# A change to a kernel

A Trainium2 kernel in Tile. Each change is traced through the code before it is run; then its result is given, and at the end why.

## The inputs

From the reference program:

~~~python
D_MODEL = 1024
BATCH = 1
SEQ = 512
DEPTH = 2
RMS_EPS = 1e-6
SSD_HEADS = 16
SSD_HEAD_DIM = 64
SSD_INNER = SSD_HEADS * SSD_HEAD_DIM
SSD_STATE = 128
SSD_GROUPS = 4
SSD_CONV = 4
SSD_CHUNK = 128
SSD_CONV_DIM = SSD_INNER + 2 * SSD_GROUPS * SSD_STATE
GLA_HEADS = 4
GLA_DK = 64
GLA_DV = 128
GLA_KEY = GLA_HEADS * GLA_DK
GLA_VAL = GLA_HEADS * GLA_DV
GLA_RANK = 16
GLA_TAU = 16.0
GLA_CHUNK = 16
ATT_PATTERNS = ((128, 1), (512, 4), (2048, 16))
ATT_GROUPS = 3
ATT_HEADS_PER_GROUP = 4
ATT_HEADS = ATT_GROUPS * ATT_HEADS_PER_GROUP
ATT_HEAD_DIM = 128
ATT_OUT = ATT_HEADS_PER_GROUP * ATT_HEAD_DIM
ATT_BLOCK = 128
ROPE_THETA = 10000.0
N_BRANCH = 3
BRANCH_WIDTHS = (SSD_INNER, GLA_VAL, ATT_OUT)
BRANCH_TOTAL = SSD_INNER + GLA_VAL + ATT_OUT
IN_WIDTHS = (SSD_INNER, SSD_CONV_DIM, SSD_HEADS, GLA_KEY, GLA_KEY, GLA_VAL, GLA_RANK, GLA_VAL,
             3 * ATT_HEADS * ATT_HEAD_DIM, N_BRANCH * D_MODEL)
IN_COLS = sum(IN_WIDTHS)
FFN_HIDDEN = 2816
FFN_CONV = 3
~~~

The reference program's inputs, by name, type and shape:

~~~text
x: float32 [1, 512, 1024]
norm1_w: float32 [2, 1024]
w_in: float32 [2, 1024, 12320]
ssd_conv_w: float32 [2, 4, 2048]
ssd_conv_b: float32 [2, 2048]
ssd_dt_bias: float32 [2, 16]
ssd_a_log: float32 [2, 16]
ssd_d: float32 [2, 16]
ssd_norm_w: float32 [2, 1024]
gla_gate_w: float32 [2, 16, 256]
gla_gate_b: float32 [2, 256]
gla_norm_w: float32 [2, 128]
w_branch: float32 [2, 2048, 1024]
w_out: float32 [2, 1024, 1024]
norm2_w: float32 [2, 1024]
ffn_up: float32 [2, 1024, 5632]
ffn_conv_w: float32 [2, 3, 2816]
ffn_conv_b: float32 [2, 2816]
ffn_down: float32 [2, 2816, 1024]
final_norm_w: float32 [1024]
~~~

## The kernel

This version passes the check below.

~~~python
import math
from collections import deque
from contextlib import ExitStack
import numpy as np
import concourse.bass as bass
import concourse.tile as tile
from concourse import mybir
from concourse._compat import with_exitstack
F32 = mybir.dt.float32
F32R = mybir.dt.float32r
I32 = mybir.dt.int32
U8 = mybir.dt.uint8
AF = mybir.ActivationFunctionType
ALU = mybir.AluOpType
AX = mybir.AxisListType
PSUM = bass.MemoryType.PSUM
P = 128
T = 512
D = 1024
KD = D // P
EPS = 1e-6
NEG = -1.0e30
C_Z, C_XBC, C_DT, C_GQ, C_GK, C_GV, C_GLR, C_GR, C_QKV, C_GATE = (
    0, 1024, 3072, 3088, 3344, 3600, 4112, 4128, 4640, 9248)
FFN = 2816
KF = FFN // P
ATT_C = 1.0 / math.sqrt(128.0)
O_N1, O_N2, O_SCW, O_SCB, O_SNW, O_GB, O_GNW, O_FCW, O_FCB, N_PC = (
    0, 8, 16, 80, 96, 104, 106, 107, 173, 195)
def weight_plan(depth):
    plan = []
    for l in range(depth):
        def cm(name, blocks):
            assert len(blocks) == 8
            plan.append(("cm", name, l, tuple(blocks)))
        def tm(col0):
            for k in range(0, KD, 2):
                plan.append(("tm", "w_in", l, (k, col0)))
        def col(name, col0):
            cm(name, [(k, col0) for k in range(KD)])
        for g in range(3):
            tm(C_QKV + 3072 + 512 * g)
        for h in range(4):
            for g in range(3):
                for s in range(2):
                    col("w_in", C_QKV + 1536 * s + (4 * g + h) * P)
        plan.append(("small", "w_in", l, None))
        for m in range(2):
            col("w_in", C_GQ + m * P)
            col("w_in", C_GK + m * P)
        tm(C_GV)
        tm(C_GR)
        for m in range(0, KD, 2):
            col("w_in", C_GATE + 2 * D + m * P)
            col("w_in", C_GATE + 2 * D + (m + 1) * P)
            cm("w_branch", [(12 + k, (m + j) * P) for j in range(2) for k in range(4)])
        for gp in range(2):
            tm(C_Z + 512 * gp)
            for g in (2 * gp, 2 * gp + 1):
                col("w_in", C_XBC + (8 + g) * P)
                col("w_in", C_XBC + (12 + g) * P)
                col("w_in", C_XBC + 2 * g * P)
                col("w_in", C_XBC + (2 * g + 1) * P)
            for m in range(4 * gp, 4 * gp + 4, 2):
                col("w_in", C_GATE + D + m * P)
                col("w_in", C_GATE + D + (m + 1) * P)
                cm("w_branch", [(8 + k, (m + j) * P) for j in range(2) for k in range(4)])
        for m in range(KD):
            col("w_in", C_GATE + m * P)
        for m in range(KD):
            col("w_branch", m * P)
        for m in range(KD):
            col("w_out", m * P)
        for j in range(KF):
            col("ffn_up", j * P)
            col("ffn_up", FFN + j * P)
        down = [(k, m * P) for m in range(KD) for k in range(KF)]
        for i in range(0, len(down), 8):
            cm("ffn_down", down[i:i + 8])
    return plan
def shape_constants():
    f = np.float32
    half = 64
    inv = (10000.0 ** (-np.arange(half, dtype=np.float64) / half)).astype(f)
    ang = (np.arange(T, dtype=f)[None, :] * inv[:, None]).astype(np.float64)
    cos, sin = np.cos(ang).astype(f), np.sin(ang).astype(f)
    rope = np.stack([np.concatenate([cos, cos]), np.concatenate([-sin, sin])], axis=1)
    i = np.arange(P)
    ident = np.eye(P, dtype=f)
    tri = (i[:, None] <= i[None, :]).astype(f)
    strict = (i[:, None] > i[None, :]).astype(f)
    mats = np.stack([ident, tri, strict], axis=1)
    m0 = np.full((P, 256), NEG, f)
    m0[:, :128][i[None, :] >= i[:, None]] = 0.0
    m0[:, 128:][i[None, :] <= i[:, None]] = 0.0
    m12 = np.full((P, 256), NEG, f)
    m12[:, :128][i[None, :] <= i[:, None]] = 0.0
    m12[:, 128:][(i[None, :] <= i[:, None]) & ((i[:, None] - i[None, :]) % 4 == 0)] = 0.0
    amask = np.stack([m0, m12], axis=1)
    to_res = (i[:, None] // 4 == i[None, :] % 32).astype(f)
    sel = np.stack([to_res, to_res.T], axis=1)
    is_r = (i[:, None] % 4 == np.arange(4)[None, :]).astype(f)
    is_b = (i[:, None] // 32 == np.arange(4)[None, :]).astype(f)
    own = np.stack([is_r, is_b], axis=1)
    own64 = np.concatenate([i[:, None] % 16 == np.arange(16)[None, :],
                            i[:, None] % 64 // 16 == np.arange(4)[None, :]], axis=1).astype(f)
    lev = np.zeros((P, 7, 64), f)
    for n in range(7):
        L = 1 << n
        c = np.arange(64)
        lev[:, n] = (i[:, None] // (2 * L) == c[None, :] // L) & (i[:, None] % (2 * L) < L)
    return {"rope": rope, "mats": mats, "amask": amask, "sel": sel, "own": own, "own64": own64, "lev": lev}
FORCED = []
BACC = {"dynamic_dma_scratch_size": 1024}
@with_exitstack
def hybrid_decoder(ctx: ExitStack, tc: tile.TileContext, ins, out):
    nc = tc.nc
    depth = ins["pc"].shape[0]
    plan = weight_plan(depth)
    pos = [0]
    ids = [0]
    def nm(s):
        ids[0] += 1
        return f"{s}_{ids[0]}"
    cp = ctx.enter_context(tc.tile_pool(name="cp", bufs=1))
    lp = ctx.enter_context(tc.tile_pool(name="lp", bufs=1))
    raw_p = ctx.enter_context(tc.tile_pool(name="raw", bufs=3))
    wgt_p = ctx.enter_context(tc.tile_pool(name="wgt", bufs=3))
    big_p = ctx.enter_context(tc.tile_pool(name="big", bufs=54))
    sml_p = ctx.enter_context(tc.tile_pool(name="sml", bufs=20))
    psum_p = ctx.enter_context(tc.tile_pool(name="psum", bufs=8, space=PSUM))
    def big(shape, dt=F32, n="b"):
        return big_p.tile(shape, dt, tag="b", name=nm(n))
    def sml(shape, dt=F32, n="s"):
        return sml_p.tile(shape, dt, tag="s", name=nm(n))
    def pp():
        return psum_p.tile([P, 512], F32, tag="ps", name=nm("pp"))
    def mx():
        return psum_p.tile([P, 512], F32, tag="ps", name=nm("mx"))
    V, A, PE = nc.vector, nc.scalar, nc.tensor
    large = deque()
    def flush():
        while large:
            o, l, r, start, stop = large.popleft()
            PE.matmul(o, lhsT=l, rhs=r, start=start, stop=stop)
    def follow():
        if large:
            o, l, r, start, stop = large.popleft()
            PE.matmul(o, lhsT=l, rhs=r, start=start, stop=stop)
    def mm(o, l, r, start, stop):
        PE.matmul(o, lhsT=l, rhs=r, start=start, stop=stop)
        follow()
    def transpose(o, i, idn):
        PE.transpose(o, i, idn)
        follow()
    def mm3(o, l, r, start, stop):
        large.append((o, l[0], r[0], start, False))
        large.append((o, l[0], r[1], False, False))
        large.append((o, l[1], r[0], False, stop))
    def f(ap):
        return ap.bitcast(F32)
    sides = []
    now = [0]
    def tick():
        now[0] = pos[0]
        for s in list(sides):
            if s[1] <= now[0]:
                step(s)
    def step(s):
        try:
            s[1] = now[0] + next(s[0])
        except StopIteration:
            sides.remove(s)
    def side(gen, lag):
        s = [gen, now[0] + lag]
        sides.append(s)
        return s
    def soon(fn):
        def once():
            fn()
            return
            yield
        side(once(), 1)
    def finish(s):
        while s in sides:
            FORCED.append((now[0], s[0].__name__))
            step(s)
    raws, units = [], []
    def fetch(n):
        while len(raws) < min(n, len(plan)):
            r = raw_p.tile([P, 1024], F32, tag="raw", name=nm("raw"))
            nc.sync.dma_start(out=r, in_=ins["wall"][len(raws)])
            raws.append(r)
    def parts(n):
        while len(units) < min(n, len(plan)):
            r = raws[len(units)]
            h = wgt_p.tile([P, 1024], F32R, tag="wh", name=nm("wh"))
            A.copy(h, r)
            lo = wgt_p.tile([P, 1024], F32R, tag="wl", name=nm("wl"))
            V.tensor_sub(lo, r, f(h))
            units.append((h, lo))
    def unit(kind):
        u = pos[0]
        assert plan[u][0] == kind, (plan[u], kind)
        pos[0] += 1
        fetch(u + 5)
        parts(u + 3)
        return units[u]
    def run():
        tick()
        flush()
    def proj_cm(o, rhs, kind="cm"):
        h, lo = unit(kind)
        for k in range(KD):
            s = slice(k * P, (k + 1) * P)
            mm3(o, (h[:, s], lo[:, s]), rhs[k], k == 0, k == KD - 1)
        run()
    def proj_tm(cols, pre=None):
        o = [pp() for _ in range(4)]
        for k in range(0, KD, 2):
            if pre and k == 0:
                pre()
            h, lo = unit("tm")
            for kk in range(2):
                s = slice(kk * 512, (kk + 1) * 512)
                for c in range(4):
                    l = (xh[k + kk][:, cols(c)], xl[k + kk][:, cols(c)])
                    mm3(o[c], l, (h[:, s], lo[:, s]), k + kk == 0, k + kk == KD - 1)
            run()
        return o
    def blk(c):
        return slice(c * P, (c + 1) * P)
    def res(r):
        return bass.ds(r, P, step=4)
    mats = cp.tile([P, 3, P], F32, name="mats")
    amask = cp.tile([P, 2, 256], F32, name="amask")
    sel = cp.tile([P, 2, P], F32, name="sel")
    own = cp.tile([P, 2, 4], F32, name="own")
    lev = cp.tile([P, 7, 256], U8, name="lev")
    xs = [cp.tile([P, T], F32, name=f"x{m}") for m in range(KD)]
    pcs, rows, gws = [], [], []
    for l in range(depth):
        pcs.append(cp.tile([P, N_PC], F32, name=f"pc{l}"))
        rows.append(cp.tile([P, 48], F32, name=f"rows{l}"))
        gws.append(cp.tile([16, 256], F32, name=f"gw{l}"))
    fnw = cp.tile([P, KD], F32, name="fnw")
    ident, tri, strict = mats[:, 0], mats[:, 1], mats[:, 2]
    ident_r = cp.tile([P, P], F32R, name="ident_r")
    own64 = cp.tile([P, 20], F32, name="own64")
    own_c = cp.tile([P, 4, P], F32R, name="own_c")
    later = cp.tile([P, T], F32R, name="later")
    ones = cp.tile([P, P], F32, name="ones")
    V.memset(ones, 1.0)
    def constants():
        for t, n in ((mats, "mats"), (own64, "own64"), (amask, "amask"), (sel, "sel"), (own, "own"), (fnw, "fnw")):
            nc.sync.dma_start(out=t, in_=ins[n])
        for l in range(depth):
            if l:
                nc.sync.dma_start(out=pcs[l], in_=ins["pc"][l])
            nc.sync.dma_start(out=rows[l], in_=ins["rows"][l].partition_broadcast(P))
            nc.sync.dma_start(out=gws[l], in_=ins["gw"][l])
        levf = big([P, 7, 64], n="levf")
        nc.sync.dma_start(out=levf, in_=ins["lev"])
        for n in range(7):
            V.tensor_copy(lev[:, n].rearrange("p (c i) -> p c i", c=4), levf[:, n:n + 1].to_broadcast([P, 4, 64]))
        V.tensor_copy(ident_r, ident)
        V.tensor_copy(own_c, own64[:, 16:20].unsqueeze(2).to_broadcast([P, 4, P]))
        V.tensor_scalar(later.rearrange("p (h t) -> p h t", h=4), strict.unsqueeze(1).to_broadcast([P, 4, P]), NEG, None, ALU.mult)
    xh = [cp.tile([P, T], F32R, name=f"xh{m}") for m in range(KD)]
    xl = [cp.tile([P, T], F32R, name=f"xl{m}") for m in range(KD)]
    xhl = list(zip(xh, xl))
    rstdB = cp.tile([P, T], F32, name="rstdB")
    rs = cp.tile([P, 8], F32, name="rs")
    hr = cp.tile([P, 4], F32, name="hr")
    def rsqrt(dst, t, n):
        i = sml([P, n], I32)
        V.tensor_scalar(i, t.bitcast(I32), 1, None, ALU.logical_shift_right)
        V.tensor_scalar(i, i, -1, 0x5F3759DF, ALU.mult, ALU.add)
        y = i.bitcast(F32)
        for it in range(3):
            a = sml([P, n])
            V.tensor_mul(a, y, y)
            V.scalar_tensor_tensor(a, a, -0.5, t, ALU.mult, ALU.mult)
            o = dst if it == 2 else sml([P, n])
            V.scalar_tensor_tensor(o, a, 1.5, y, ALU.add, ALU.mult)
            y = o
    def split(h, lo, src, w):
        A.activation(h, src, AF.Copy, scale=w)
        V.scalar_tensor_tensor(lo, src, w, f(h), ALU.mult, ALU.subtract)
    def square(m, acc):
        if m == 0:
            A.activation(acc, xs[m], AF.Square)
        else:
            sq = big([P, T], n="sq")
            A.activation(sq, xs[m], AF.Square)
            V.tensor_add(acc, acc, sq)
    def norm_split(m, w):
        split(xh[m], xl[m], xs[m], w[:, m:m + 1])
    def norm_stats(acc, both):
        n = 8 if both else 4
        ss = mx()
        for c in range(n):
            mm(ss[:, c:c + 1], acc[:, blk(c) if c < 4 else res(c - 4)], ones[:, 0:1], True, True)
        return factors(ss, n)
    def factors(ss, n):
        t = sml([P, n])
        V.tensor_scalar(t, ss[:, :n], 1.0 / D, EPS, ALU.mult, ALU.add)
        rsqrt(rs[:, :n], t, n)
        if n == 8:
            V.tensor_scalar(hr, rs[:, :4], 0.5, None, ALU.mult)
        dg = big([P, T], n="dg")
        for c in range(4):
            V.tensor_scalar(dg[:, blk(c)], ident, rs[:, c:c + 1], None, ALU.mult)
        return dg
    def norm_side(acc, both):
        dg = norm_stats(acc, both)
        yield 1
        b = mx()
        mm(b, ones, dg, True, True)
        A.copy(rstdB, b)
    def attention(yh, yl, pre):
        vt = []
        for g in range(3):
            o = proj_tm(blk, pre) if g == 0 else proj_tm(res)
            tl = []
            for c in range(4):
                v = big([P, T], n="v")
                j = c if g == 0 else 4 + c
                A.activation(v, o[c], AF.Copy, scale=rs[:, j:j + 1])
                tl.append(v)
            vt.append(tl)
        cosR, sinR = big([P, T], n="cosR"), big([P, T], n="sinR")
        for i, t in enumerate((cosR, sinR)):
            nc.sync.dma_start(out=t, in_=ins["rope"][:, i])
            V.tensor_mul(t, t, rstdB)
        return [side(attention_head(h, vt, rope_proj(cosR, sinR), yh[h], yl[h]), 2) for h in range(4)]
    def rope_proj(cosR, sinR):
        qk = []
        for g in range(3):
            for s in range(2):
                o = pp()
                proj_cm(o, xhl)
                sw = big([P, T], n="sw")
                A.copy(sw[:64], o[64:])
                A.copy(sw[64:], o[:64])
                a = big([P, T], n="ra")
                V.tensor_mul(a, o, cosR)
                V.tensor_mul(sw, sw, sinR)
                t = big([P, T], n="qk")
                tv = t if g == 0 else t.rearrange("p (r i) -> p i r", r=4)
                av = a if g == 0 else a.rearrange("p (i r) -> p i r", r=4)
                sv = sw if g == 0 else sw.rearrange("p (i r) -> p i r", r=4)
                V.tensor_add(tv, av, sv)
                qk.append(t)
        return qk
    def attention_head(h, vt, qk, yh, yl):
        hc = blk(h)
        st = [sml([P, 2, 4], n="st") for _ in range(2)]
        pr = []
        for d in range(2):
            for half in range(2):
                s = mx()
                for j in range(2):
                    n = 2 * half + j
                    if d == 0:
                        lo = 0 if n else P
                        mm(s[:, 256 * j + lo:256 * j + 256], qk[0][:, blk(n)],
                           qk[1][:, P * n - P + lo:P * n + P], True, True)
                    else:
                        for g in range(2):
                            mm(s[:, 256 * j + P * g:256 * j + P * g + P], qk[2 + 2 * g][:, blk(n)],
                               qk[3 + 2 * g][:, blk(n)], True, True)
                p = big([P, 2, 256], n="pr")
                for j in range(2):
                    n = 2 * half + j
                    lo = P if (d == 0 and n == 0) else 0
                    V.tensor_tensor_reduce(p[:, j, lo:], s[:, 256 * j + lo:256 * j + 256], amask[:, d, lo:],
                                           1.0, NEG, ALU.add, ALU.max, st[d][:, 0, n:n + 1])
                pr.append(p)
        for d in range(2):
            nb = sml([P, 4], n="nb")
            V.tensor_scalar(nb, st[d][:, 0], -ATT_C, None, ALU.mult)
            for n in range(4):
                lo = P if (d == 0 and n == 0) else 0
                p = pr[2 * d + n // 2][:, n % 2, lo:]
                A.activation(p, p, AF.Exp, bias=nb[:, n:n + 1], scale=ATT_C, accum_out=st[d][:, 1, n:n + 1])
        ex = sml([P, 4, 2, 4], n="ex")
        for kd in range(2):
            V.tensor_mul(ex[:, :, kd], st[0][:, kd].unsqueeze(2).to_broadcast([P, 4, 4]),
                         own[:, 0].unsqueeze(1).to_broadcast([P, 4, 4]))
        yield 2
        x0 = mx()
        mm(x0[:, :32], sel[:, 0], ex.rearrange("p b a r -> p (b a r)"), True, True)
        s0b = sml([P, 4, 8], n="s0b")
        V.tensor_mul(s0b, x0[:, :32].rearrange("p (b k) -> p b k", b=4),
                     own[:, 1].unsqueeze(2).to_broadcast([P, 4, 8]))
        s0 = sml([P, 2, 4], n="s0")
        V.tensor_reduce(s0.rearrange("p a b -> p (a b)"), s0b.rearrange("p b k -> p k b"), AX.X, ALU.add)
        mxx = sml([P, 4], n="mxx")
        V.tensor_tensor(mxx, s0[:, 0], st[1][:, 0], ALU.max)
        df = sml([P, 2, 4], n="df")
        V.tensor_sub(df[:, 0], s0[:, 0], mxx)
        V.tensor_sub(df[:, 1], st[1][:, 0], mxx)
        A.activation(df, df, AF.Exp, scale=ATT_C)
        den = sml([P, 2, 4], n="den")
        V.tensor_mul(den[:, 0], s0[:, 1], df[:, 0])
        V.tensor_mul(den[:, 1], st[1][:, 1], df[:, 1])
        V.tensor_add(den[:, 0], den[:, 0], den[:, 1])
        V.reciprocal(den[:, 0], den[:, 0])
        V.tensor_mul(df, df, den[:, 0:1].to_broadcast([P, 2, 4]))
        back = sml([P, 4, 4], n="back")
        V.tensor_mul(back, df[:, 0].unsqueeze(2).to_broadcast([P, 4, 4]),
                     own[:, 1].unsqueeze(1).to_broadcast([P, 4, 4]))
        yield 1
        x1 = mx()
        mm(x1[:, :16], sel[:, 1], back.rearrange("p r b -> p (r b)"), True, True)
        w0r = sml([P, 4, 4], n="w0r")
        V.tensor_mul(w0r, x1[:, :16].rearrange("p (r b) -> p r b", r=4),
                     own[:, 0].unsqueeze(2).to_broadcast([P, 4, 4]))
        w0 = sml([P, 4], n="w0")
        V.tensor_reduce(w0, w0r.rearrange("p r b -> p b r"), AX.X, ALU.add)
        for d in range(2):
            for n in range(4):
                lo = P if (d == 0 and n == 0) else 0
                p = pr[2 * d + n // 2][:, n % 2, lo:]
                w = w0[:, n:n + 1] if d == 0 else df[:, 1, n:n + 1]
                V.tensor_scalar(p, p, w, None, ALU.mult)
        yield 1
        pt = []
        for d in range(2):
            for half in range(2):
                q = mx()
                for n in range(4):
                    if d == 0 and half == 0 and n == 0:
                        continue
                    transpose(q[:, blk(n)], pr[2 * d + n // 2][:, n % 2, half * P:half * P + P], ident)
                t = big([P, T], n="pt")
                lo = 1 if (d == 0 and half == 0) else 0
                if d == 0:
                    tv = t.rearrange("p (b r j) -> p b j r", b=4, r=4)[:, lo:]
                    qv = q.rearrange("p (b j r) -> p b j r", b=4, r=4)[:, lo:]
                else:
                    tv, qv = t, q
                (V.tensor_copy if half else A.copy)(tv, qv)
                pt.append(t)
        yield 1
        o = mx()
        for g in range(2):
            for r in range(4):
                mm(o[:, blk(r)], vt[1 + g][r][:, hc], pt[2 + g][:, blk(r)], g == 0 and r == 0, False)
        ov = o.rearrange("p (r b j) -> p b r j", r=4, b=4)
        for half in range(2):
            for b in range(1 - half, 4):
                mm(ov[:, b], vt[0][b - 1 + half][:, hc],
                   pt[half][:, blk(b)].rearrange("p (r j) -> p r j", r=4), False, half == 1 and b == 3)
        on = o.rearrange("p (r i) -> p r i", r=4)
        A.copy(yh.rearrange("p (i r) -> p r i", r=4), on)
        V.tensor_sub(yl.rearrange("p (i r) -> p r i", r=4), on, f(yh).rearrange("p (i r) -> p r i", r=4))
    def small_proj():
        o = pp()
        proj_cm(o, xhl, "small")
        gd = big([64, T], n="gd")
        V.tensor_mul(gd, o[:64], rstdB[:64])
        return gd
    def gla_decay(l, gd, las):
        pc, gw = pcs[l], gws[l]
        for m in range(2):
            o = mx()
            mm(o, gw[:, blk(m)], gd[:16], True, True)
            p0, p1 = big([P, T], n="p0"), big([P, T], n="p1")
            V.tensor_scalar(p0, o, pc[:, O_GB + m:O_GB + m + 1], None, ALU.add)
            V.tensor_scalar(p1, p0, 0.0, None, ALU.min)
            V.scalar_tensor_tensor(p0, p1, 2.0, p0, ALU.mult, ALU.subtract)
            las.append((p0, p1))
        for p0, p1 in las:
            A.activation(p0, p0, AF.Exp)
        for p0, p1 in las:
            A.activation(p0, p0, AF.Ln, bias=1.0)
        for p0, p1 in las:
            V.tensor_sub(p1, p1, p0)
        yield 1
    def gla(l, gd, yh, yl):
        pc = pcs[l]
        las = []
        d = side(gla_decay(l, gd, las), 1)
        qk = []
        for m in range(2):
            o = pp()
            proj_cm(o, xhl)
            q = big([P, T], n="gq")
            V.scalar_tensor_tensor(q, o, 0.125, rstdB, ALU.mult, ALU.mult)
            o = pp()
            proj_cm(o, xhl)
            k = big([P, T], n="gk")
            V.tensor_mul(k, o, rstdB)
            qk.append((q, k))
        vt, wt = [], []
        o = proj_tm(blk)
        for c in range(4):
            v = big([P, T], n="gv")
            A.activation(v, o[c], AF.Copy, scale=rs[:, c:c + 1])
            vt.append(v)
        o = proj_tm(blk)
        for c in range(4):
            w = big([P, T], n="gw")
            A.activation(w, o[c], AF.Tanh, scale=hr[:, c:c + 1])
            V.scalar_tensor_tensor(w, w, 1.0, o[c], ALU.add, ALU.mult)
            wt.append(w)
        finish(d)
        return [side(gla_pair(m, qk[m], las[m][1], vt, wt, pc, yh, yl), 1 + m) for m in range(2)]
    def gla_pair(m, qk, cum, vt, wt, pc, yh, yl):
        q, k = qk
        suf = big([P, T], n="suf")
        V.memset(suf, 0.0)
        ksb = [big([P, T], n="ksb") for _ in range(2)]
        qsb = [big([P, 2, 256], n="qsb") for _ in range(2)]
        for t in ksb + qsb:
            V.memset(t, 0.0)
        hp = [slice(0, 64), slice(64, 128)]
        S = [big([P, 2, 2, P], n="S") for _ in range(2)]
        X = []
        for j in range(2):
            o = mx()
            for c in range(4):
                mm(o[:, blk(c)], k[hp[j], blk(c)], q[hp[j], blk(c)], True, True)
            for x in range(2):
                V.tensor_mul(S[x][:, :, j], o[:, 256 * x:256 * x + 256].rearrange("p (c t) -> p c t", c=2),
                             ident.unsqueeze(1).to_broadcast([P, 2, P]))
        for n in range(9):
            L = 1 << n
            G = 256 // L
            def two(t):
                return t.rearrange("p (g w i) -> p g w i", g=G, w=2)
            cv, sv, qv, kv = two(cum), two(suf), two(q), two(k)
            ex = big([P, 2, 256], n="ex")
            e0, e1 = (ex[:, w].rearrange("p (g i) -> p g i", g=G) for w in range(2))
            A.activation(e1, cv[:, :, 1], AF.Exp, scale=1.0 / 16.0)
            qs = qsb[n % 2]
            for j in range(2):
                V.tensor_mul(qs[hp[j], j].rearrange("p (g i) -> p g i", g=G), qv[hp[j], :, 1], e1[hp[j]])
            ks = ksb[n % 2]
            if n == 0:
                V.tensor_copy(two(ks)[:, :, 0], kv[:, :, 0])
            else:
                A.activation(e0, sv[:, :, 0], AF.Exp, scale=1.0 / 16.0)
                V.tensor_mul(two(ks)[:, :, 0], kv[:, :, 0], e0)
            yield 2
            if n < 7:
                o = mx()
                for c in range(4):
                    mm(o[:, blk(c)].rearrange("p (j i) -> p j i", j=2), ks[:, blk(c)],
                       qs[:, :, c * 64:c * 64 + 64], True, True)
                for x in range(2):
                    V.copy_predicated(S[x].rearrange("p c j (g w i) -> p (c j g) w i", w=2, i=L)[:, :, 1],
                                      lev[:, n].rearrange("p (g i) -> p g i", i=L),
                                      o[:, 256 * x:256 * x + 256].rearrange("p (g i) -> p g i", i=L))
            else:
                o = [mx() for _ in range(n - 6)]
                w = 128 if n == 7 else 256
                for c in range(2):
                    b = o[0][:, 256 * c:256 * c + 256] if n == 7 else o[c]
                    mm(b.rearrange("p (j i) -> p j i", j=2), ks[:, blk(2 * c if n == 7 else c)],
                       qs[:, :, w * c:w * c + w] if n == 7 else qs, True, True)
                for b in o:
                    x = big([P, T], n="X")
                    A.copy(x, b)
                    X.append(x)
            if n < 8:
                V.tensor_add(sv[:, :, 0], sv[:, :, 0], cv[:, :, 1, L - 1:L].to_broadcast([P, G, L]))
                V.tensor_add(cv[:, :, 1], cv[:, :, 1], cv[:, :, 0, L - 1:L].to_broadcast([P, G, L]))
        yield 2
        ss = sml([P, 8], n="gss")
        os_ = []
        for c in range(4):
            if c % 2 == 0:
                ob = mx()
            for j in range(2):
                o = ob[:, (c % 2) * 256 + j * P:(c % 2) * 256 + j * P + P]
                terms = [(S[c // 2][:, c % 2, j], c)]
                if c % 2:
                    terms.append((X[0][:, 256 * (c // 2) + P * j:256 * (c // 2) + P * j + P], c - 1))
                if c >= 2:
                    terms += [(X[1 + s][:, 256 * j + (c - 2) * P:256 * j + (c - 2) * P + P], s) for s in range(2)]
                for i, (sT, s) in enumerate(terms):
                    mm(o, sT, vt[s][:, (2 * m + j) * P:(2 * m + j + 1) * P], i == 0, i == len(terms) - 1)
                os_.append(o)
        for i, o in enumerate(os_):
            jk = big([P, P], n="jk")
            A.activation(jk, o, AF.Square, accum_out=ss[:, i:i + 1])
        V.tensor_scalar(ss, ss, 1.0 / P, EPS, ALU.mult, ALU.add)
        ro = sml([P, 8], n="ro")
        rsqrt(ro, ss, 8)
        V.tensor_mul(ro.rearrange("p (c j) -> p c j", j=2), ro.rearrange("p (c j) -> p c j", j=2),
                     hr.unsqueeze(2).to_broadcast([P, 4, 2]))
        ys = []
        for c in range(4):
            y = big([P, 256], n="gy")
            for j in range(2):
                i = 2 * c + j
                V.scalar_tensor_tensor(y[:, blk(j)], os_[i], ro[:, i:i + 1],
                                       wt[c][:, (2 * m + j) * P:(2 * m + j + 1) * P], ALU.mult, ALU.mult)
            ys.append(y)
        yield 2
        for j in range(2):
            o = mx()
            for c in range(4):
                transpose(o[:, blk(c)], ys[c][:, blk(j)], ident)
            split(yh[2 * m + j], yl[2 * m + j], o, pc[:, O_GNW:O_GNW + 1])
    def ssd_decay(l, gd, dec):
        n = 64
        rw = rows[l]
        nA = sml([P, 16], n="nA")
        A.activation(nA, rw[:, 16:32], AF.Exp)
        o = mx()
        for c in range(4):
            transpose(o[:, 16 * c:16 * c + 16], gd[32:48, blk(c)], ident[32:48, 32:48])
        pre = sml([P, 4, 16], n="pre")
        V.tensor_add(pre, o[:, :64].rearrange("p (c h) -> p c h", c=4), rw[:, :16].unsqueeze(1).to_broadcast([P, 4, 16]))
        pre = pre.rearrange("p a b -> p (a b)")
        mn = sml([P, n], n="mn")
        V.tensor_scalar(mn, pre, 0.0, None, ALU.min)
        u = sml([P, n], n="u")
        V.scalar_tensor_tensor(u, mn, 2.0, pre, ALU.mult, ALU.subtract)
        A.activation(u, u, AF.Exp)
        rd = sml([P, n], n="rd")
        V.tensor_scalar(rd, u, 2.0, None, ALU.add)
        V.reciprocal(rd, rd)
        z = sml([P, n], n="z")
        V.tensor_mul(z, u, rd)
        z2 = sml([P, n], n="z2")
        V.tensor_mul(z2, z, z)
        p = sml([P, n], n="p")
        V.tensor_scalar(p, z2, 1.0 / 17.0, None, ALU.mult)
        for c in (15.0, 13.0, 11.0, 9.0, 7.0, 5.0, 3.0):
            V.scalar_tensor_tensor(p, p, 1.0 / c, z2, ALU.add, ALU.mult)
        V.scalar_tensor_tensor(p, p, 1.0, z, ALU.add, ALU.mult)
        dt = lp.tile([P, 64], F32, tag="dt", name=nm("dt"))
        V.tensor_sub(mn, pre, mn)
        V.scalar_tensor_tensor(dt, p, 2.0, mn, ALU.mult, ALU.add)
        a = sml([P, n], n="a")
        V.scalar_tensor_tensor(a.rearrange("p (c h) -> p c h", h=16), dt.rearrange("p (c h) -> p c h", h=16), -1.0,
                               nA.unsqueeze(1).to_broadcast([P, 4, 16]), ALU.mult, ALU.mult)
        yield 4
        o = mx()
        mm(o[:, 0:64], tri, a, True, True)
        mm(o[:, 64:128], strict, a, True, True)
        mm(o[:, 128:192], ones, a, True, True)
        e = lp.tile([P, 3, 64], F32, tag="dec", name=nm("dec"))
        A.activation(e.rearrange("p a b -> p (a b)"), o[:, :192], AF.Exp)
        dte = lp.tile([P, 64], F32, tag="dte", name=nm("dte"))
        V.tensor_mul(dte, dt, e[:, 1])
        ac2 = big([P, 2, 64], n="ac2")
        V.tensor_copy(ac2, o[:, 0:64].unsqueeze(1).to_broadcast([P, 2, 64]))
        nac = lp.tile([P, 64], F32, tag="nac", name=nm("nac"))
        V.tensor_scalar(nac, o[:, 0:64], -1.0, None, ALU.mult)
        yield 1
        o = mx()
        transpose(o[:, :P], ac2.rearrange("p a b -> p (a b)"), ident)
        z = lp.tile([P, P], F32R, tag="acr", name=nm("acr"))
        A.copy(z, o[:, :P])
        V.tensor_sub(z[64:], o[64:, :P], f(z)[64:])
        dec.extend([dt, nac, z, e, dte])
    def halved(l):
        cw = lp.tile([P, 80], F32, tag="scw", name=nm("scw"))
        V.tensor_scalar(cw, pcs[l][:, O_SCW:O_SCW + 80], 0.5, None, ALU.mult)
        return cw
    def conv_silu(o, width, w, b, dst):
        x = big([P, T], n="cx")
        V.tensor_mul(x, o, rstdB)
        v = big([P, T], n="cv")
        A.activation(v, x, AF.Identity, bias=b, scale=w(width - 1))
        for i in range(1, width):
            V.scalar_tensor_tensor(v[:, i:], x[:, :T - i], w(width - 1 - i), v[:, i:], ALU.mult, ALU.add)
        def end():
            A.activation(x, v, AF.Tanh)
            V.scalar_tensor_tensor(dst, x, 1.0, v, ALU.add, ALU.mult)
        return end
    def ssd_half(l, gp, dec, yh, yl):
        o = proj_tm(blk)
        wt = []
        for c in range(4):
            w = big([P, T], n="zw")
            A.activation(w, o[c], AF.Tanh, scale=hr[:, c:c + 1])
            V.scalar_tensor_tensor(w, w, 1.0, o[c], ALU.add, ALU.mult)
            wt.append(w)
        cw = halved(l)
        out = []
        for g in (2 * gp, 2 * gp + 1):
            ch = []
            for i in (8 + g, 12 + g, 2 * g, 2 * g + 1):
                o = pp()
                proj_cm(o, xhl)
                t = big([P, T], n="xbc")
                soon(conv_silu(o, 4, lambda j: cw[:, 4 * i + j:4 * i + j + 1], cw[:, 64 + i:65 + i], t))
                ch.append(t)
            zw = [w[:, (g % 2) * 256:(g % 2) * 256 + 256] for w in wt]
            out.append(side(ssd_group(l, g, dec, ch, zw, yh, yl), 3))
        return out
    def bc4(ap):
        return ap.unsqueeze(2).to_broadcast([P, 4, 64])
    def ssd_group(l, g, dec, ch, zw, yh, yl):
        dt, nac, acr, e, dte = dec
        pc, rw = pcs[l], rows[l]
        bT, cT, x0, x1 = ch
        xg = big([P, 4, P], F32R, n="xg")
        V.tensor_mul(xg, f(acr).unsqueeze(1).to_broadcast([P, 4, P]),
                     own64[:, 4 * g:4 * g + 4].unsqueeze(2).to_broadcast([P, 4, P]))
        yield 1
        def hs(t, c):
            return t[:, c * 16 + 4 * g:c * 16 + 4 * g + 4]
        xdt, xd, xe = [], [], []
        for cc in range(2):
            o = mx()
            for c in range(2):
                for i, x in enumerate((x0, x1)):
                    transpose(o[:, 256 * c + P * i:256 * c + P * i + P], x[:, blk(2 * cc + c)], ident)
            td, tD, te = big([P, 2, 256], n="xdt"), big([P, 2, 256], n="xD"), big([P, 2, 256], n="xe")
            for c in range(2):
                ov = o[:, 256 * c:256 * c + 256].rearrange("p (h d) -> p h d", h=4)
                def v4(t):
                    return t[:, c].rearrange("p (h d) -> p h d", h=4)
                V.tensor_mul(v4(td), ov, bc4(hs(dt, 2 * cc + c)))
                V.tensor_mul(v4(tD), ov, bc4(rw[:, 32 + 4 * g:36 + 4 * g]))
                if 2 * cc + c < 3:
                    V.tensor_mul(v4(te), ov, bc4(hs(dte, 2 * cc + c)))
                xdt.append(td[:, c])
                xd.append(tD[:, c])
                xe.append(te[:, c])
        yield 1
        o = mx()
        for c in range(3):
            transpose(o[:, blk(c)], bT[:, blk(c)], ident)
        bt = big([P, 384], n="bt")
        A.copy(bt, o[:, :384])
        o = mx()
        for c in range(4):
            mm(o[:, blk(c)], bT[:, blk(c)], cT[:, blk(c)], True, True)
        cb = big([P, 4, P], n="cb")
        A.copy(cb.rearrange("p c t -> p (c t)"), o)
        ss = sml([P, 4], n="sss")
        ys = []
        def chunk(c, mt, prev):
            yd = mx()
            for h in range(4):
                mm(yd[:, 64 * h:64 * h + 64], mt[:, h], xdt[c][:, 64 * h:64 * h + 64], True, True)
            if c:
                mm(yd[:, 256:512], cT[:, blk(c)], prev, True, True)
            if c < 3:
                so = mx()
                mm(so[:, :256], bt[:, blk(c)], xe[c], True, True)
            y = big([P, 256], n="sy")
            V.tensor_add(y, yd[:, :256], xd[c])
            if c:
                t1 = big([P, 4, 64], n="t1")
                V.tensor_mul(t1, yd[:, 256:512].rearrange("p (h d) -> p h d", h=4), bc4(hs(e[:, 0], c)))
                V.tensor_add(y, y, t1.rearrange("p a b -> p (a b)"))
            nx = None
            if c < 3:
                nx = big([P, 256], n="prev")
                if c == 0:
                    V.tensor_copy(nx, so[:, :256])
                else:
                    V.tensor_mul(nx.rearrange("p (h d) -> p h d", h=4), prev.rearrange("p (h d) -> p h d", h=4),
                                 bc4(hs(e[:, 2], c)))
                    V.tensor_add(nx, nx, so[:, :256])
            V.scalar_tensor_tensor(y, y, hr[:, c:c + 1], zw[c], ALU.mult, ALU.mult)
            jk = big([P, 256], n="jk")
            A.activation(jk, y, AF.Square, accum_out=ss[:, c:c + 1])
            ys.append(y)
            return nx
        yield 1
        prev = None
        mts = []
        for c in range(6):
            if c < 4:
                sg = mx()
                mm(sg, own_c[:, c], xg.rearrange("p a b -> p (a b)"), True, False)
                mm(sg, ident_r, later, False, True)
                mt = big([P, 4, P], n="M")
                for h in range(4):
                    A.activation(mt[:, h], sg[:, blk(h)], AF.Exp, bias=nac[:, 16 * c + 4 * g + h:16 * c + 4 * g + h + 1])
                V.tensor_mul(mt, mt, cb[:, c:c + 1].to_broadcast([P, 4, P]))
                mts.append(mt)
            if c > 1:
                prev = chunk(c - 2, mts[c - 2], prev)
            yield 1
        V.tensor_scalar(ss, ss, 1.0 / 256.0, EPS, ALU.mult, ALU.add)
        ro = sml([P, 4], n="sro")
        rsqrt(ro, ss, 4)
        for c in range(4):
            A.activation(ys[c], ys[c], AF.Copy, scale=ro[:, c:c + 1])
        yield 2
        for i in range(2):
            o = mx()
            for c in range(4):
                transpose(o[:, blk(c)], ys[c][:, blk(i)], ident)
            split(yh[2 * g + i], yl[2 * g + i], o, pc[:, O_SNW + 2 * g + i:O_SNW + 2 * g + i + 1])
    def gate():
        o = pp()
        proj_cm(o, xhl)
        th = big([P, T], n="th")
        V.tensor_mul(th, o, rstdB)
        soon(lambda: A.activation(th, th, AF.Tanh, scale=0.5))
        return th
    def branch(yhl, merged, ksz, ms, ths=None, last=None):
        step = 8 // ksz
        for m0 in range(ms[0], ms[1], step):
            if ths is None:
                ths = [gate() for _ in range(step)]
            th, ths = ths[:step], ths[step:] or None
            h, lo = unit("cm")
            us = [pp() for _ in range(step)]
            for j in range(step):
                for k in range(ksz):
                    s = blk(j * ksz + k)
                    mm3(us[j], (h[:, s], lo[:, s]), yhl[k], k == 0, k == ksz - 1)
            run()
            for j in range(step):
                m = m0 + j
                o = us[j]
                if merged[m] is None:
                    merged[m] = big([P, T], n="mg")
                    V.scalar_tensor_tensor(merged[m], th[j], 1.0, o, ALU.add, ALU.mult)
                else:
                    t = th[j]
                    V.scalar_tensor_tensor(t, t, 1.0, o, ALU.add, ALU.mult)
                    if last is None:
                        V.tensor_add(merged[m], merged[m], t)
                    else:
                        V.tensor_add(t, merged[m], t)
                        mh, ml = last[m]
                        A.activation(mh, t, AF.Copy, scale=0.5)
                        V.scalar_tensor_tensor(ml, t, 0.5, f(mh), ALU.mult, ALU.subtract)
    def pairs(n, s):
        return [big([P, T], F32R, n=s + "h") for _ in range(n)], [big([P, T], F32R, n=s + "l") for _ in range(n)]
    ctx.enter_context(tc.manual_schedule(engines={mybir.EngineType.PE}))
    def new_acc():
        return lp.tile([P, T], F32, tag="acc", name=nm("acc"))
    def first():
        acc = new_acc()
        nc.sync.dma_start(out=pcs[0], in_=ins["pc"][0])
        for m in range(KD):
            nc.sync.dma_start(out=xs[m], in_=ins["xT"][:, m])
            if m in (0, 3, 7):
                fetch(1 + (m + 1) // 4)
        constants()
        for m in range(KD):
            norm_split(m, pcs[0][:, O_N1:O_N1 + 8])
            if m in (0, 2):
                parts(1 + m // 2)
        for m in range(KD):
            square(m, acc)
        side(norm_side(acc, True), 4)
    for l in range(depth):
        pc = pcs[l]
        merged = [None] * KD
        ya = pairs(4, "ya")
        att = attention(*ya, first if l == 0 else None)
        gd = small_proj()
        yg = pairs(4, "yg")
        gl = gla(l, gd, *yg)
        dec = []
        sd = side(ssd_decay(l, gd, dec), 1)
        for s in att:
            finish(s)
        branch(list(zip(*ya)), merged, 4, (0, KD))
        ysd = pairs(8, "ys")
        ss = ssd_half(l, 0, dec, *ysd)
        for s in gl:
            finish(s)
        branch(list(zip(*yg)), merged, 4, (0, 4))
        ss += ssd_half(l, 1, dec, *ysd)
        branch(list(zip(*yg)), merged, 4, (4, KD))
        ths = [gate() for _ in range(KD)]
        for s in ss:
            finish(s)
        mhl = list(zip(*pairs(8, "mg")))
        branch(list(zip(*ysd)), merged, 8, (0, KD), ths, mhl)
        acc = new_acc()
        for m in range(KD):
            o = pp()
            proj_cm(o, mhl)
            V.tensor_add(xs[m], xs[m], o)
            norm_split(m, pc[:, O_N2:O_N2 + 8])
            square(m, acc)
        side(norm_side(acc, False), 2)
        cw = lp.tile([P, 88], F32, tag="fcw", name=nm("fcw"))
        V.tensor_scalar(cw, pc[:, O_FCW:O_FCW + 88], 0.5, None, ALU.mult)
        hhl = []
        for j in range(KF + 1):
            if j < KF:
                og, ov = pp(), pp()
                proj_cm(og, xhl)
                proj_cm(ov, xhl)
                nxt = (j, og, ov)
            if j:
                i, og, ov = last
                s = big([P, T], n="fs")
                conv_silu(og, 3, lambda t: cw[:, 3 * i + t:3 * i + t + 1], cw[:, 66 + i:67 + i], s)()
                V.tensor_mul(s, s, ov)
                h, lo = big([P, T], F32R, n="hh"), big([P, T], F32R, n="hl")
                A.copy(h, s)
                V.tensor_sub(lo, s, f(h))
                hhl.append((h, lo))
            last = nxt
        acc = new_acc()
        end = l + 1 == depth
        idx = 0
        for m in range(KD):
            o = pp()
            for k in range(KF):
                if idx % 8 == 0:
                    run()
                    wh, wl = unit("cm")
                s = blk(idx % 8)
                mm3(o, (wh[:, s], wl[:, s]), hhl[k], k == 0, k == KF - 1)
                idx += 1
            run()
            t = big([P, T], n="dn")
            V.tensor_mul(t, o, rstdB)
            V.tensor_add(xs[m], xs[m], t)
            if not end:
                norm_split(m, pcs[l + 1][:, O_N1:O_N1 + 8])
                square(m, acc)
            elif m < KD - 1:
                square(m, acc)
                A.activation(xs[m], xs[m], AF.Copy, scale=fnw[:, m:m + 1])
        if not end:
            side(norm_side(acc, True), 2)
    sq = big([P, T], n="sq")
    A.activation(sq, xs[KD - 1], AF.Square)
    ss = mx()
    for c in range(4):
        mm(ss[:, c:c + 1], acc[:, blk(c)], ones[:, 0:1], c == 0, False)
    for c in range(4):
        mm(ss[:, c:c + 1], sq[:, blk(c)], ones[:, 0:1], False, c == 3)
    A.activation(xs[KD - 1], xs[KD - 1], AF.Copy, scale=fnw[:, KD - 1:KD])
    dg = factors(ss, 4)
    b = mx()
    mm(b, ones, dg, True, True)
    for m in range(KD):
        V.tensor_mul(xs[m], xs[m], b)
        (nc.sync if m % 2 else A).dma_start(out=out[:, m], in_=xs[m])
    assert pos[0] == len(plan)
def lay_out(inputs):
    a = {k: np.asarray(v) for k, v in inputs.items()}
    depth = a["w_in"].shape[0]
    plan = weight_plan(depth)
    wall = np.empty((len(plan), P, 1024), np.float32)
    for u, (kind, name, l, what) in enumerate(plan):
        w = a[name][l]
        if kind == "cm":
            v = wall[u].reshape(P, 8, P)
            for i, (k, c) in enumerate(what):
                v[:, i] = w[k * P:(k + 1) * P, c:c + P]
        elif kind == "small":
            v = wall[u].reshape(P, KD, P)
            v[:] = 0.0
            v[:, :, 0:16] = w[:, C_GLR:C_GLR + 16].reshape(KD, P, 16).transpose(1, 0, 2)
            v[:, :, 32:48] = w[:, C_DT:C_DT + 16].reshape(KD, P, 16).transpose(1, 0, 2)
        else:
            k, c = what
            wall[u].reshape(P, 2, 512)[:] = w[k * P:(k + 2) * P, c:c + 512].reshape(2, P, 512).transpose(1, 0, 2)
    def chan(v):
        return v.reshape(v.shape[0], -1, P).transpose(0, 2, 1)
    def taps(v):
        d, t, n = v.shape
        return v.transpose(0, 2, 1).reshape(d, n // P, P, t).transpose(0, 2, 1, 3).reshape(d, P, -1)
    pc = np.concatenate([chan(a["norm1_w"]), chan(a["norm2_w"]), taps(a["ssd_conv_w"]), chan(a["ssd_conv_b"]),
                         chan(a["ssd_norm_w"]), chan(a["gla_gate_b"]), chan(a["gla_norm_w"]), taps(a["ffn_conv_w"]),
                         chan(a["ffn_conv_b"])], axis=2)
    o = {
        "wall": wall,
        "xT": a["x"][0].T.reshape(KD, P, T).transpose(1, 0, 2),
        "pc": pc,
        "rows": np.concatenate([a["ssd_dt_bias"], a["ssd_a_log"], a["ssd_d"]], axis=1),
        "gw": a["gla_gate_w"],
        "fnw": chan(a["final_norm_w"][None])[0],
    }
    o.update(shape_constants())
    return {k: np.ascontiguousarray(v) for k, v in o.items()}
def kernel(**inputs):
    import concourse.bacc as _bacc
    from concourse.bass_utils import run_bass_kernel_spmd as _run
    arrays = lay_out(inputs)
    nc = _bacc.Bacc("TRN2", target_bir_lowering=False, num_devices=1, **BACC)
    args = {n: nc.dram_tensor(f"in_{n}", a.shape, mybir.dt.from_np(a.dtype), kind="ExternalInput").ap()
            for n, a in arrays.items()}
    out = nc.dram_tensor("out_0_dram", (P, KD, T), F32, kind="ExternalOutput").ap()
    with tile.TileContext(nc) as tc:
        hybrid_decoder(tc, args, out)
    r = _run(nc, [{f"in_{n}": a for n, a in arrays.items()}], core_ids=[0])
    y = r.results[0]["out_0_dram"]
    return np.ascontiguousarray(y.transpose(1, 0, 2).reshape(D, T).T)[None]
~~~

## The check

Each version is built for the chip and then run in the instruction-level simulator with its race detector on. The run must end, and the outputs must be finite and agree with the reference within bounds. A version can fail by a data race, a semaphore race, a deadlock, NaN or inf, wrong values, a read of memory that it has not written, or a refusal by the build. The simulator fills memory that was never written with NaN and refuses most reads of bytes that still belong to an earlier tile. Tile gives a tile its slot at its first write; tiles of one tag take their slots in the order in which the code first writes them, while other ready work may be reordered; a deadlock over slots is found when the kernel is built.

## Change 1, to the kernel above

~~~diff
--- before.py
+++ after.py
@@ -124,9 +124,9 @@
         return f"{s}_{ids[0]}"
     cp = ctx.enter_context(tc.tile_pool(name="cp", bufs=1))
     lp = ctx.enter_context(tc.tile_pool(name="lp", bufs=1))
-    raw_p = ctx.enter_context(tc.tile_pool(name="raw", bufs=3))
+    raw_p = ctx.enter_context(tc.tile_pool(name="raw", bufs=4))
     wgt_p = ctx.enter_context(tc.tile_pool(name="wgt", bufs=3))
-    big_p = ctx.enter_context(tc.tile_pool(name="big", bufs=54))
+    big_p = ctx.enter_context(tc.tile_pool(name="big", bufs=52))
     sml_p = ctx.enter_context(tc.tile_pool(name="sml", bufs=20))
     psum_p = ctx.enter_context(tc.tile_pool(name="psum", bufs=8, space=PSUM))
     def big(shape, dt=F32, n="b"):
@@ -203,7 +203,7 @@
         u = pos[0]
         assert plan[u][0] == kind, (plan[u], kind)
         pos[0] += 1
-        fetch(u + 5)
+        fetch(u + 6)
         parts(u + 3)
         return units[u]
     def run():
@@ -245,10 +245,8 @@
         gws.append(cp.tile([16, 256], F32, name=f"gw{l}"))
     fnw = cp.tile([P, KD], F32, name="fnw")
     ident, tri, strict = mats[:, 0], mats[:, 1], mats[:, 2]
-    ident_r = cp.tile([P, P], F32R, name="ident_r")
     own64 = cp.tile([P, 20], F32, name="own64")
     own_c = cp.tile([P, 4, P], F32R, name="own_c")
-    later = cp.tile([P, T], F32R, name="later")
     ones = cp.tile([P, P], F32, name="ones")
     V.memset(ones, 1.0)
     def constants():
@@ -263,9 +261,7 @@
         nc.sync.dma_start(out=levf, in_=ins["lev"])
         for n in range(7):
             V.tensor_copy(lev[:, n].rearrange("p (c i) -> p c i", c=4), levf[:, n:n + 1].to_broadcast([P, 4, 64]))
-        V.tensor_copy(ident_r, ident)
         V.tensor_copy(own_c, own64[:, 16:20].unsqueeze(2).to_broadcast([P, 4, P]))
-        V.tensor_scalar(later.rearrange("p (h t) -> p h t", h=4), strict.unsqueeze(1).to_broadcast([P, 4, P]), NEG, None, ALU.mult)
     xh = [cp.tile([P, T], F32R, name=f"xh{m}") for m in range(KD)]
     xl = [cp.tile([P, T], F32R, name=f"xl{m}") for m in range(KD)]
     xhl = list(zip(xh, xl))
@@ -651,15 +647,15 @@
         V.tensor_mul(dte, dt, e[:, 1])
         ac2 = big([P, 2, 64], n="ac2")
         V.tensor_copy(ac2, o[:, 0:64].unsqueeze(1).to_broadcast([P, 2, 64]))
-        nac = lp.tile([P, 64], F32, tag="nac", name=nm("nac"))
-        V.tensor_scalar(nac, o[:, 0:64], -1.0, None, ALU.mult)
+        acu = lp.tile([P, 64], F32, tag="acu", name=nm("acu"))
+        V.tensor_copy(acu, o[:, 0:64])
         yield 1
         o = mx()
         transpose(o[:, :P], ac2.rearrange("p a b -> p (a b)"), ident)
         z = lp.tile([P, P], F32R, tag="acr", name=nm("acr"))
         A.copy(z, o[:, :P])
         V.tensor_sub(z[64:], o[64:, :P], f(z)[64:])
-        dec.extend([dt, nac, z, e, dte])
+        dec.extend([dt, acu, z, e, dte])
     def halved(l):
         cw = lp.tile([P, 80], F32, tag="scw", name=nm("scw"))
         V.tensor_scalar(cw, pcs[l][:, O_SCW:O_SCW + 80], 0.5, None, ALU.mult)
@@ -699,7 +695,7 @@
     def bc4(ap):
         return ap.unsqueeze(2).to_broadcast([P, 4, 64])
     def ssd_group(l, g, dec, ch, zw, yh, yl):
-        dt, nac, acr, e, dte = dec
+        dt, acu, acr, e, dte = dec
         pc, rw = pcs[l], rows[l]
         bT, cT, x0, x1 = ch
         xg = big([P, 4, P], F32R, n="xg")
@@ -736,7 +732,7 @@
         for c in range(4):
             mm(o[:, blk(c)], bT[:, blk(c)], cT[:, blk(c)], True, True)
         cb = big([P, 4, P], n="cb")
-        A.copy(cb.rearrange("p c t -> p (c t)"), o)
+        V.tensor_mul(cb, o.rearrange("p (c t) -> p c t", c=4), tri.unsqueeze(1).to_broadcast([P, 4, P]))
         ss = sml([P, 4], n="sss")
         ys = []
         def chunk(c, mt, prev):
@@ -774,11 +770,12 @@
         for c in range(6):
             if c < 4:
                 sg = mx()
-                mm(sg, own_c[:, c], xg.rearrange("p a b -> p (a b)"), True, False)
-                mm(sg, ident_r, later, False, True)
+                mm(sg, own_c[:, c], xg.rearrange("p a b -> p (a b)"), True, True)
                 mt = big([P, 4, P], n="M")
                 for h in range(4):
-                    A.activation(mt[:, h], sg[:, blk(h)], AF.Exp, bias=nac[:, 16 * c + 4 * g + h:16 * c + 4 * g + h + 1])
+                    j = 16 * c + 4 * g + h
+                    A.activation(mt[:, h], sg[:, blk(h)], AF.Relu, bias=acu[:, j:j + 1], scale=-1.0)
+                A.activation(mt, mt, AF.Exp, scale=-1.0)
                 V.tensor_mul(mt, mt, cb[:, c:c + 1].to_broadcast([P, 4, P]))
                 mts.append(mt)
             if c > 1:
~~~

### Trace

1. Hunks in diff order.
 - Pools: `raw` goes from 3 to 4 slots, `big` from 54 to 52.
 - `unit`: `fetch(u + 5)` becomes `fetch(u + 6)`.
 - Tiles `ident_r` ([P,128]) and `later` ([P,512]) go, together with their fills in `constants`.
 - `ssd_decay`: `nac` (negated) becomes `acu` (plain copy) under tag `acu`, in `lp`; `dec` carries it.
 - `ssd_group`: unpacks `acu`; `cb` is a Vector product of PSUM `o` and `tri`; the second matmul into `sg` goes and the first takes stop=True; `mt` is a per-head Relu, then one Exp in place.

2. Space per partition: raw +4096 B, big −2·2048 = −4096 B, `ident_r` −512 B, `later` −2048 B, and `acu` replaces `nac` at the same size. The net is −2560 B, so no overflow arises.

3. Raw ring. Can four slots hold what `fetch(u + 6)` asks for? In steady state the call for unit u writes raw u+5. The preceding `parts(u + 2)` has already read raws up to u+1. Unread raws are u+2, u+3, u+4 and the new u+5: four. At the start, `first` fetches 3 and runs `parts(2)`; then u=0 fetches raws 3, 4, 5 while raw 2 is unread: 2, 3, 4, 5, again four. At the end `min(n, len(plan))` stops it. Closed by `bufs=4`. The `wh`/`wl` rings still see `parts(u + 3)`.

4. Removed names. `ident_r` and `later` were read only by `mm(sg, ident_r, later, False, True)`, which is gone. `nac` was read only by the old Exp bias. `strict` is still read by `mm(o[:, 64:128], strict, a, True, True)`. No dangling name.

5. The mask algebra. `sg[s,t]` is ac_t, broadcast over partitions: `own_c[:, c]` selects the hi row and the lo row of chunk c, and `xg` keeps head h. Relu with `scale=-1.0` and `bias=acu` gives max(ac_s − ac_t, 0); Exp with scale −1 gives exp(−that).
 For s ≤ t, is ac_s ≥ ac_t? `a` is dt·(−1)·nA with nA = exp(...) > 0, and dt = 2p + (pre − min(pre,0)) is nonnegative, so the cumulative sum does not increase. The result is exp(ac_t − ac_s), as before; a rounding excess at s = t is clipped to exp(0).
 For s > t the Relu gives 0 and the Exp gives 1, where the old mask gave 0. That 1 is multiplied by `cb`, which must be zero there: `cb[s,t]` comes from lhsT `bT`, rhs `cT`, hence partition s, free t, times `tri`, which is `i[:, None] <= i[None, :]`, 1 for s ≤ t. The orientation agrees. All exponents are ≤ 0, so no inf times zero arises.

6. Operands. `V.tensor_mul(cb, o..., tri...)` has one PSUM input, within the limit of one that the Trainium skill's PSUM page sets for VectorE, and writes SBUF float32. `o` has all four 128-column blocks written. `tri` is `mats[:, 1]`, loaded by DMA in `constants`. Relu takes a [P,1] bias pointer `acu[:, j:j+1]` with j = 16c+4g+h, at most 63 for c=3, g=3, h=3. The four Relus fill all of `mt` before the whole-tile Exp; Tile orders these same-engine dependencies. Relu appears in the exp table set by the ScalarE page, so no wrong set is forced.

7. `sg` accumulation: one matmul with start and stop over [P,512], one bank. `xg` carries hi plus lo on 64+64 partitions, so a single matmul sums them; the removed one only added the mask. One fewer `mm` means one fewer `follow()`, so one queued large matmul moves to a later pop or to `flush()`, in queue order.

8. `acu` is written from `o[:, 0:64]` in the same step as `nac` was, before `dec.extend`. The layer 1 tile waits for layer 0's last Relu, and layer 0's groups are traced to their end before that.

9. `big` at 52: can more than 52 be live in trace order? Let G be the unit count at the end of `gla`. The heaviest places:
 - FFN, i=21: 42 + x, v, s = 45, then s, h, lo = 45; down phase 44 + t + sq = 46.
 - Attention branch at G+12: two GLA pairs 20 (q, k, cum, suf, 2 ksb, 2 qsb, 2 S each), vt/wt 8, ya 8, merged 6, th 2, ex 1 = 45.
 - Attention heads: at most about 37, as vt 12, pr/pt 8 and ya 8 dominate.
 - Final branch: ysd 16, merged 8, ths 8, plus two for each new pair replacing two: about 34.

10. The second-half SSD overlap is heavier. Units: `ssd_half(l, 1)` takes G+31 to G+42; group 2 starts at G+41, group 3 at G+45; the branch for m 4 to 7 takes G+43 to G+48. Base live: merged 8, yg 8, ysd of groups 0 and 1 8, zw 4 = 28.
 - G+45: th 2, group 2 at c=1 holds 12, group 3 holds 5: 47.
 - G+46: group 2 at c=2 peaks at 15 with group 3 at 5: 48. After it, group 2 holds cT, xg, td 2, tD 2, te 2, bt, cb, M1, M2, one y, prev = 14. Group 3 ends its second step with bT, cT, xg and six products = 9 (x0 and x1 die with the transposes, before the last three are written). Sum 51. Then `gate()` writes th: 52.
 - G+47: c=3 reads `xg` for the last time in the `sg` matmul, before M3 is written: 52 − 1 + 1 = 52. Then cb, M1, td0 and te0 die before the next `big` write.
 - G+48: th 2, group 2 at most 9 with its new tile, group 3 at 10: 49.
 The top is exactly 52.

11. Does an exact fit deadlock? Each new tile at those points needs only tiles whose last reader was traced earlier, and the traced order of PE is kept. So the traced order itself reaches every slot with 52. The question closes on `bufs=52`, with no slack.

12. PSUM tags and the `sml` pool are unchanged: `sg`, `o`, `yd` and `so` are still one bank each, and `cb` is evacuated by Vector instead of Scalar before `chunk`.

13. Weighing. No fault was found in values, operands, names or the raw ring. The riskiest element is the `big` pool at an exactly full 52 around G+46 and G+47, closed by the count in step 10. The riskiest new access is the masked `cb`, closed by the `tri` orientation. The forecast is a pass.

Verdict before the run: it passes the check (chance of passing: 83 in 100).

### Result

The version passed the check.

## Why change 1 passed

A near version produced NaN or inf:

~~~text
NonfiniteError: dt.float32@mx_785_4064_set+256:[[512, 128], [1, 128]]_acted has 1109 nonfinite elements, 6.768798828125%
~~~

From that version to this one:

~~~diff
--- before.py
+++ after.py
@@ -21,5 +21,4 @@
 EPS = 1e-6
 NEG = -1.0e30
-BIG = 3.0e38
 C_Z, C_XBC, C_DT, C_GQ, C_GK, C_GV, C_GLR, C_GR, C_QKV, C_GATE = (
     0, 1024, 3072, 3088, 3344, 3600, 4112, 4128, 4640, 9248)
@@ -126,7 +125,7 @@
     cp = ctx.enter_context(tc.tile_pool(name="cp", bufs=1))
     lp = ctx.enter_context(tc.tile_pool(name="lp", bufs=1))
-    raw_p = ctx.enter_context(tc.tile_pool(name="raw", bufs=3))
+    raw_p = ctx.enter_context(tc.tile_pool(name="raw", bufs=4))
     wgt_p = ctx.enter_context(tc.tile_pool(name="wgt", bufs=3))
-    big_p = ctx.enter_context(tc.tile_pool(name="big", bufs=54))
+    big_p = ctx.enter_context(tc.tile_pool(name="big", bufs=52))
     sml_p = ctx.enter_context(tc.tile_pool(name="sml", bufs=20))
     psum_p = ctx.enter_context(tc.tile_pool(name="psum", bufs=8, space=PSUM))
@@ -205,5 +204,5 @@
         assert plan[u][0] == kind, (plan[u], kind)
         pos[0] += 1
-        fetch(u + 5)
+        fetch(u + 6)
         parts(u + 3)
         return units[u]
@@ -649,6 +648,6 @@
         ac2 = big([P, 2, 64], n="ac2")
         V.tensor_copy(ac2, o[:, 0:64].unsqueeze(1).to_broadcast([P, 2, 64]))
-        nac = lp.tile([P, 64], F32, tag="nac", name=nm("nac"))
-        V.tensor_scalar(nac, o[:, 0:64], -1.0, None, ALU.mult)
+        acu = lp.tile([P, 64], F32, tag="acu", name=nm("acu"))
+        V.tensor_copy(acu, o[:, 0:64])
         yield 1
         o = mx()
@@ -657,5 +656,5 @@
         A.copy(z, o[:, :P])
         V.tensor_sub(z[64:], o[64:, :P], f(z)[64:])
-        dec.extend([dt, nac, z, e, dte])
+        dec.extend([dt, acu, z, e, dte])
     def halved(l):
         cw = lp.tile([P, 80], F32, tag="scw", name=nm("scw"))
@@ -697,5 +696,5 @@
         return ap.unsqueeze(2).to_broadcast([P, 4, 64])
     def ssd_group(l, g, dec, ch, zw, yh, yl):
-        dt, nac, acr, e, dte = dec
+        dt, acu, acr, e, dte = dec
         pc, rw = pcs[l], rows[l]
         bT, cT, x0, x1 = ch
@@ -775,6 +774,8 @@
                 mt = big([P, 4, P], n="M")
                 for h in range(4):
-                    A.activation(mt[:, h], sg[:, blk(h)], AF.Exp, bias=nac[:, 16 * c + 4 * g + h:16 * c + 4 * g + h + 1])
-                V.scalar_tensor_tensor(mt, mt, BIG, cb[:, c:c + 1].to_broadcast([P, 4, P]), ALU.min, ALU.mult)
+                    j = 16 * c + 4 * g + h
+                    A.activation(mt[:, h], sg[:, blk(h)], AF.Relu, bias=acu[:, j:j + 1], scale=-1.0)
+                A.activation(mt, mt, AF.Exp, scale=-1.0)
+                V.tensor_mul(mt, mt, cb[:, c:c + 1].to_broadcast([P, 4, P]))
                 mts.append(mt)
             if c > 1:
~~~

The most breakable place is the exponent for s > t, once the `NEG` mask matmul is gone. There `sg + bias` is ac_t − ac_s ≥ 0, and `AF.Exp` of it can overflow before any masking.

`A.activation(mt[:, h], sg[:, blk(h)], AF.Relu, bias=acu[:, j:j + 1], scale=-1.0)` clips max(ac_s − ac_t, 0), and the following `AF.Exp` with `scale=-1.0` gets only exponents ≤ 0. The entries wrongly equal to 1 are zeroed because `cb` is multiplied by `tri` first.

The near version kept `AF.Exp, bias=nac[...]` on the unmasked `sg` and relied on `ALU.min` with `BIG` afterwards. Its message names an `mx` tile at `+256`, 128×128, `_acted`: likely head 2's `blk(2)` of `sg`. 1109 of 16384 elements is the printed 6.768798828125 percent. The activation's result itself was nonfinite, so the later clamp came too late for the checker. That rule comes from the message: a nonfinite activation result stops the run.

The original version was protected by `mm(sg, ident_r, later, False, True)`, which added −1e30 where s > t. Whether the clamped form would be right on a chip is not run.

The trace in hindsight. The forecast was right. Step 5 decided it: the signs and the Relu clip keep every exponent at or below zero, and the `tri` mask zeroes the entries that come out as 1. One false count stands in step 9: "44 + t + sq = 46". `V.tensor_add(xs[m], xs[m], t)` reads `t` last before `square` writes `sq`, so the count is 45; nothing depends on it. Step 10's 28 + 14 + 9 + 1 = 52 recounts correctly. Step 11 argued from the traced order that an exact fit builds; the pass settles that the build finds no slot deadlock with 52 `big` and four `raw` slots. It does not settle the result on a chip.

To carry over. When an additive mask before an exponential is replaced by a multiplicative one after it, check that the exponent is bounded before the exponential; a clamp after it does not help where the checker inspects the activation result.
